# A change to a kernel

A Trainium2 kernel in raw Bass. Each change is traced through the code before it is run; then its result is given, and at the end why.

## The inputs

From the reference program:

~~~python
D_MODEL = 1024
BATCH = 1
SEQ = 256
DEPTH = 1
MLA_HEADS = 8
MLA_Q_RANK = 384
MLA_KV_RANK = 256
MLA_NOPE = 64
MLA_ROPE = 32
MLA_V = 64
ROPE_BASE = 10000.0
DIFF_HEADS = 4
DIFF_D = 64
IN_SPLITS = (MLA_Q_RANK, MLA_KV_RANK, MLA_ROPE,
             2 * DIFF_HEADS * DIFF_D, 2 * DIFF_HEADS * DIFF_D, DIFF_HEADS * 2 * DIFF_D)
IN_WIDTH = sum(IN_SPLITS)
IN_OFFSETS = tuple(int(v) for v in np.cumsum(IN_SPLITS)[:-1])
REL_BUCKETS = 32
REL_MAX_DIST = 128
MEM_LEN = 256
MEM_HEADS = 4
MEM_HEAD_DIM = D_MODEL // MEM_HEADS
D_FF = 2816
Q_BLOCK = 128
ALPHA = (2.0 * DEPTH) ** 0.25
BETA = (8.0 * DEPTH) ** -0.25
LN_EPS = 1e-5
RMS_EPS = 1e-6
DEPTH_2 = 2
HEAD_DIM = 64
N_HEADS = D_MODEL // HEAD_DIM
HEADS_A = (N_HEADS * 3) // 8
HEADS_B = N_HEADS // 4
HEADS_C = N_HEADS - HEADS_A - HEADS_B
D_A = HEADS_A * HEAD_DIM
D_B = HEADS_B * HEAD_DIM
D_C = HEADS_C * HEAD_DIM
D_MIX = D_A + D_B + D_C
D_PROJ = 2 * D_A + 2 * D_B + 3 * D_C
CONV_A_WIDTH = 31
CONV_C_WIDTH = 3
def setup_inputs(seed=0):
    out = dict(first_inputs(seed))
    for name, value in second_inputs(seed + 1).items():
        if name != "x":
            out[name + "_2"] = value
    for name, value in third_inputs(seed + 2).items():
        if name != "x":
            out[name + "_3"] = value
    return out
def setup_inputs(seed=0):
    import zlib
    import numpy as np
    out = dict(_drawn_inputs(seed))
    spreads = {}
    factors = {'q_norm_g': 8.0,
     'kv_norm_g': 8.0,
     'lam_q1': 3.017,
     'lam_k1': 4.56,
     'lam_q2': 2.973,
     'lam_k2': 4.108,
     'diff_norm_g': 3.338,
     'b_gate': 4.084,
     'norm1_g_3': 8.0,
     'q_norm_g_3': 8.0,
     'k_norm_g_3': 8.0,
     'conv_b_3': 8.0,
     'd_skip_3': 200.0,
     'ssd_norm_g_3': 8.0,
     'norm2_g_3': 8.0,
     'w_peer_q_3': 3.755,
     'peer_keys1_3': 3.769,
     'peer_keys2_3': 3.819,
     'peer_u_3': 4.098,
     'peer_v_3': 3.735}
    for name, (base, spread) in spreads.items():
        noise = np.random.default_rng([zlib.crc32(name.encode()), seed]).standard_normal(out[name].shape)
        drawn = base * np.exp(spread * noise) if base else spread * noise
        out[name] = __import__('jax').numpy.asarray(drawn.astype(out[name].dtype))
    for name, factor in factors.items():
        out[name] = (out[name] * factor).astype(out[name].dtype)
    return out
~~~

## The kernel

This version passes the check below. Parts that the changes do not touch are left out, as marked.

~~~python
import math
from contextlib import ExitStack
import numpy as np
import concourse.bass as bass
from concourse import mybir
from concourse.alu_op_type import AluOpType as ALU
F32 = mybir.dt.float32
F32R = mybir.dt.float32r
U32 = mybir.dt.uint32
ACT = mybir.ActivationFunctionType
AX = mybir.AxisListType
P = 128
D = 1024
SEQ = 256
NT = SEQ // P
KD = D // P
F = 2816
NF = F // P
RING = 4
PAIRS = 3
# ... lines 21 to 37 left out
NKEY = 128
class Stage:
    def __init__(self, kind, slot, tile, cols, ends, split, widths=(), nk=0):
        self.kind, self.slot, self.tile, self.cols, self.split = kind, slot, tile, cols, split
# ... lines 42 to 46 left out
def plan():
    stages = {}
    slot = tile = 0
# ... lines 50 to 52 left out
        slot, tile = slot + len(cols), tile + len(ends)
# ... lines 54 to 98 left out
    add("peer", "peer", [SLOT] * 2 * NKEY, [2 * NKEY] * 2, True)
# ... lines 100 to 137 left out
NA, NB = 24, 12
N0 = NA + NB
def peer_up(f):
    return f if f <= N0 else N0 + 1 + 3 * (f - N0 - 1) if f <= 2 * N0 else 4 * N0 + 1 + 2 * (f - 2 * N0 - 1)
def peer_down(f):
    if f < N0:
        return N0 + 1 + 3 * f + 2
    if f < 2 * N0:
        return N0 + 1 + 3 * (f - N0) + 1
    return 2 * NKEY - 1 if f == NKEY - 1 else 4 * N0 + 1 + 2 * (f - 2 * N0) + 1
def pack_stream(x):
# ... lines 149 to 151 left out
        slot, c0 = s.slot, 0
# ... lines 153 to 211 left out
    u = x["peer_u_3"][0].reshape(NKEY, NKEY, KD, P)
    v = x["peer_v_3"][0].reshape(NKEY, NKEY, D)
    for f in range(NKEY):
# ... lines 215 to 253 left out
def pack_diag(x):
    out = np.zeros((2, P, NDIAG, P), np.float32)
    r = np.arange(P)
    for l in range(2):
        for f in range(3):
            c = slice(f * P, (f + 1) * P)
# ... lines 260 to 288 left out
def build(nc, wstream, rows, mixrow, cols, diag, consts, relb, keys, x_tok, xT_in, memT_in, ws, out, tbuf):
    ctx = ExitStack()
    with ctx:
# ... lines 292 to 294 left out
        def S(name):
            if name not in sems:
                sems[name] = ctx.enter_context(nc.semaphore(name))
            return sems[name]
# ... lines 299 to 309 left out
        psum = ctx.enter_context(nc.psum_tensor("psum", [P, 8, HALF], F32))
# ... lines 311 to 349 left out
        class Splitter:
# ... lines 351 to 353 left out
            def one(self, o, turn=0):
                eng, s = self.eng, self.slots[o]
                w = COLS[s]
                raw, hi = ring[:, s % RING, 0:w], wpair[:, 0, o % PAIRS, 0:w]
                if self.high:
# ... lines 359 to 361 left out
                    eng.copy(hi, raw).then_inc(S("w_hi"), 1)
                else:
                    eng.wait_ge(S("w_hi"), o + 1 + LOOP * turn)
                    eng.tensor_tensor(wpair[:, 1, o % PAIRS, 0:w], raw, hi.bitcast(F32), ALU.subtract)\
# ... lines 366 to 379 left out
        def products(pe, out_, a, b, start, stop_, signal=None):
            terms = [(0, 0), (0, 1), (1, 0)] if len(a) == 2 else [(0, 0)]
            for n, (i, j) in enumerate(terms):
                last = n == len(terms) - 1
                mm = pe.matmul(out_, a[i], b[j], start=start and n == 0, stop=stop_ and last)
                if last and signal is not None:
# ... lines 386 to 390 left out
        def both_products(pe, b, a, k, signal):
            def upper(**kw):
                return pe.matmul(b.rearrange("p (a s) -> p a s", a=2), a[0], xpair[:, :, k, :], start=k == 0, **kw)
            def lower():
                return pe.matmul(b[:, 0:SEQ], a[1], xpair[:, 0, k, :], start=False, stop=False)
            if k < KD - 1:
                release(upper(stop=False))
                lower()
            else:
                release(lower())
                upper(stop=True).then_inc(S(signal), 1)
        def part(w, c):
            return [a[:, c] for a in w]
# ... lines 404 to 406 left out
        def hold(slot):
            held.append(slot)
# ... lines 409 to 443 left out
        def pe_tok(pe, name, src, ns=range(8)):
            s = STAGES[name]
            slot = ([s.slot] + s.ends)[ns[0]]
            for n, w in enumerate(s.widths):
# ... lines 448 to 453 left out
                for k0 in range(0, s.nk, kper):
# ... lines 455 to 458 left out
                    for t in range(NT):
                        for k in ks:
                            rhs = part(ws_, slice((k - k0) * w, (k - k0 + 1) * w))
# ... lines 462 to 464 left out
                    hold(slot)
                    slot += 1
        def pe_tok_piece(pe, name, src, i):
# ... lines 468 to 476 left out
            for t in range(NT):
                for k in ks:
                    end = k == s.nk - 1
                    products(pe, piece_bank(t), src(k, t), part(ws_, slice((k - ks[0]) * HALF, (k - ks[0] + 1) * HALF)),
                             k == 0, end, f"lin_done{t}" if end else None)
            hold(s.slot + i)
        def piece_bank(t):
            return psum[:, 2 + t, :]
        def pe_feat(pe, name, src, after=None, middle=None):
            s = STAGES[name]
            for n in range(s.ntile):
# ... lines 488 to 490 left out
                for t in range(2):
                    for j in range(2):
                        slot = s.slot + 4 * n + 2 * t + j
                        w = weights(pe, slot)
                        for k in range(KD):
                            x_part(pe, k)
                            products(pe, bank(g, t)[:, j * SEQ:(j + 1) * SEQ], part(w, slice(k * P, (k + 1) * P)),
                                     [x_[:, k, :] for x_ in src], k == 0, k == KD - 1,
                                     f"lin_done{t}" if j == 1 and k == KD - 1 else None)
                        hold(slot)
                    if t == 0 and middle is not None:
                        middle(n)
                if after is not None:
                    after(n)
        def pe_transpose(pe, name, srcs, ready=None):
            for i, group in enumerate(srcs):
                if ready is not None and i % ready[2] == 0:
# ... lines 508 to 540 left out
        def quarter(i):
            return slice(4 * (i % 2), 4 * (i % 2) + 4), tt(i // 2)
# ... lines 543 to 559 left out
            dve.tensor_tensor(to, frm, x_block(name, i, 0)[0].bitcast(F32), ALU.subtract)\
               .then_inc(S(f"tr_out{(Q[name] + i) % 2}"), 1)
        def dve_x(dve, name):
            for i in (0, 2, 1, 3) if name in NORMS else range(4):
                x_lo(dve, name, i)
        fresh = []
        def x_comes(name):
            fresh.append((name, 0))
        def x_part(pe, k):
            if not fresh:
                return
            name, i = fresh[0]
            step = 4 if name in NORMS else 2
            if k == step * i:
                if name == "ffn0":
                    pe.wait_ge(S("x0_lo"), i + 1)
                else:
                    q = Q[name] + i + (2 if step == 4 else 0)
                    pe.wait_ge(S(f"tr_out{q % 2}"), q // 2 + 1)
                fresh.pop()
                if step * (i + 1) < KD:
                    fresh.append((name, i + 1))
        def pe_ffn(pe, name):
            s = STAGES[name]
            n, f0 = NF, FT0[name]
            def up(f, i=0):
                if f + f0 >= 2:
                    pe.wait_ge(S("hid_out"), f0 + f - 1 + (LOOP // 3) * i)
                for j in range(2):
                    slot = s.slot + up_slot(f) + j
                    w = weights(pe, slot, i)
                    for k in range(KD):
                        x_part(pe, k)
                        both_products(pe, up_bank(f0 + f, j), part(w, slice(k * P, (k + 1) * P)), k,
                                      "up_done" if j == 0 else "hid_done")
                    hold(slot)
            def down(f, i=0):
                slot = s.slot + down_slot(f)
                w = weights(pe, slot, i)
                if f == 0:
                    wait_lin(pe, s.tile)
                pe.wait_ge(S("hid_out"), f0 + f + 1 + (LOOP // 3) * i)
                for nn in range(2):
                    for t in range(NT):
                        products(pe, bank(s.tile + nn, t), [hpair[:, a, (f0 + f) % 2, tt(t)] for a in (0, 1)],
                                 part(w, slice(nn * HALF, (nn + 1) * HALF)), f == 0, False,
                                 "down_done" if nn + t == 2 else None)
                hold(slot)
            body, head = LOOP // 3, 2
            turns = (n - head - 1) // body
            up(0)
            for f in range(head):
                up(f + 1)
                down(f)
            with pe.Fori(0, turns) as i:
                for f in range(head, head + body):
                    up(f + 1, i)
                    down(f, i)
            for f in range(head + turns * body, n - 1):
                up(f + 1)
                if f < n - 2:
                    down(f)
            pe_last_downs(pe, s, f0 + n - 2, [s.slot + down_slot(n - 2), s.slot + down_slot(n - 1)])
        def pe_last_downs(pe, s, h, slots):
            ws_ = []
            for t, nn, j in ((0, 0, 0), (0, 1, 0), (0, 0, 1), (0, 1, 1), (1, 0, 0), (1, 0, 1), (1, 1, 0), (1, 1, 1)):
                if (t, nn) == (0, 0):
                    ws_.append(weights(pe, slots[j]))
                    pe.wait_ge(S("hid_out"), h + j + 1)
                products(pe, bank(s.tile + nn, t), [hpair[:, a, (h + j) % 2, tt(t)] for a in (0, 1)],
                         part(ws_[j], slice(nn * HALF, (nn + 1) * HALF)), False, j == 1,
                         f"lin_done{t}" if j == 1 else None)
            for slot in slots:
                hold(slot)
        H0 = FT0["peer"]
        D0 = H0 - 2 * (H0 // NF)
        def pe_peer_up(pe, f, i=0, step=0, ks=range(KD)):
            s = STAGES["peer"]
            slot = s.slot + peer_up(f)
            if ks[0] == 0:
# ... lines 640 to 645 stand in the diff
                         [xpair[:, a, k, :] for a in (0, 1)], k == 0, k == KD - 1,
                         "hid_done" if k == KD - 1 else None)
            if ks[-1] == KD - 1:
                hold(slot)
        def pe_peer_down(pe, h, f, i=0, step=0):
            s = STAGES["peer"]
            slot = s.slot + peer_down(f)
            w = weights(pe, slot, i)
            pe.wait_ge(S("hid_out"), H0 + h + 1 + step * i)
            for nn in range(2):
                for t in range(NT):
                    products(pe, bank(s.tile + nn, t), [hpair[:, a, h % 2, tt(t)] for a in (0, 1)],
                             part(w, slice(nn * HALF, (nn + 1) * HALF)), h == 0, False,
                             "down_done" if nn + t == 2 else None)
            hold(slot)
        def pe_peer(pe):
            def round3(k, i=0):
                pe_peer_up(pe, N0 + 1 + k, i, 4)
                pe_peer_down(pe, 2 * k, N0 + k, i, 8)
                pe_peer_down(pe, 2 * k + 1, k, i, 8)
            def round2(f, i=0):
                pe_peer_up(pe, f + 1, i, 6)
                pe_peer_down(pe, f, f, i, 6)
            pe_peer_up(pe, N0)
            for k in range(4):
                round3(k)
            with pe.Fori(0, N0 // 4 - 2) as i:
                for k in range(4, 8):
                    round3(k, i)
            for k in range(N0 - 4, N0):
                round3(k)
            with pe.Fori(0, (NKEY - 2 - 2 * N0) // 6) as i:
                for f in range(2 * N0, 2 * N0 + 6):
                    round2(f, i)
            pe_peer_up(pe, NKEY - 1)
            s = STAGES["peer"]
            pe_last_downs(pe, s, H0 + NKEY - 2, [s.slot + peer_down(NKEY - 2), s.slot + peer_down(NKEY - 1)])
        def whole(f):
            return small[:, (f % 2) * SEQ:(f % 2 + 1) * SEQ]
        def gated(f):
            return small[:, 512 + (f % 2) * SEQ:512 + (f % 2 + 1) * SEQ]
        def loop_tiles(eng, split, name, step):
            n, per = NF, 3
            o = ORDER[STAGES[name].slot][1]
            body, head = LOOP // per, 2
            turns = (n - head - 1) // body
            def turn(f, i=0):
                step(f, i)
                if f < n - 1:
                    for k in range(per * (f + 1), per * (f + 2)):
                        split.one(o + k, i)
            split.to(o + per)
            for f in range(head):
                turn(f)
            with eng.Fori(0, turns) as i:
                for f in range(head, head + body):
                    turn(f, i)
            for f in range(head + turns * body, n):
                turn(f)
            split.at = o + per * n
            split.cover(name, more=1)
        def act_ffn(act, split, name):
            f0 = FT0[name]
            def step(f, i):
                i = (LOOP // 3) * i
                act.wait_ge(S("gate_add"), f0 + f + 1 + i)
                act.activation(gated(f0 + f), gated(f0 + f), ACT.Silu).then_inc(S("hid_act"), 1)
            loop_tiles(act, split, name, step)
        def dve_ffn(dve, split, name):
            f0 = FT0[name]
            d0 = f0 - 2 * (f0 // NF)
            def step(f, i):
                i = (LOOP // 3) * i
                h = f0 + f
                if h >= 2:
                    dve.wait_ge(S("hid_out"), h - 1 + i)
                dve.wait_ge(S("up_done"), h + 1 + i)
                b = up_bank(h, 0)
                dve.tensor_reduce(gated(h), b.rearrange("p (a s) -> p s a", a=2), AX.X, ALU.add).then_inc(S("gate_add"), 1)
                dve.wait_ge(S("hid_done"), h + 1 + i)
                b = up_bank(h, 1)
                dve.tensor_reduce(whole(h), b.rearrange("p (a s) -> p s a", a=2), AX.X, ALU.add).then_inc(S("up_add"), 1)
                dve.wait_ge(S("up_add"), h + 1 + i)
                dve.wait_ge(S("hid_act"), h + 1 + i)
                if f >= 2:
                    dve.wait_ge(S("down_done"), d0 + f - 1 + i)
                dve.tensor_tensor(whole(h), gated(h), whole(h), ALU.mult).then_inc(S("hid_whole"), 1)
                dve.wait_ge(S("hid_whole"), h + 1 + i)
                dve_halves(dve, h, whole(h), h + 1 + i)
            loop_tiles(dve, split, name, step)
        def dve_halves(dve, h, src, count):
            dve.tensor_copy(hpair[:, 0, h % 2, :], src).then_inc(S("hid_hi"), 1)
            dve.wait_ge(S("hid_hi"), count)
            dve.tensor_tensor(hpair[:, 1, h % 2, :], src, hpair[:, 0, h % 2, :].bitcast(F32), ALU.subtract)\
# ... lines 740 to 762 stand in the diff
            with act.Fori(0, N0 // 4 - 2) as i:
                for k in range(4, 8):
                    round3(k, i)
            for k in range(N0 - 4, N0):
                round3(k, 0, 3 if k < N0 - 1 else 2)
            round2(2 * N0)
            turns = (NKEY - 3 - 2 * N0) // 6
            with act.Fori(0, turns) as i:
                for f in range(2 * N0 + 1, 2 * N0 + 7):
                    round2(f, i)
            for f in range(2 * N0 + 1 + 6 * turns, NKEY - 1):
# ... lines 774 to 783 stand in the diff
                if h >= 2:
                    dve.wait_ge(S("down_done"), D0 + h - 1 + hi * i)
                dve.tensor_tensor(whole(h), gated(f), weight(f + step * i), ALU.mult).then_inc(S("hid_whole"), 1)
                dve.wait_ge(S("hid_whole"), whole_count(k) + wi * i)
                dve_halves(dve, h, whole(h), H0 + h + 1 + hi * i)
            def early_tile(k, i, wi):
                h = 2 * k + 1
                if h >= 2:
                    dve.wait_ge(S("down_done"), D0 + h - 1 + 8 * i)
                if k < NA:
                    src = ga[:, bass.ds(k + 4 * i, 1), :].rearrange("p o s -> p (o s)")
                else:
                    src = whole(h)
                    g = gb[:, bass.ds(k - NA + 4 * i, 1), :].rearrange("p o s -> p (o s)")
                    dve.tensor_tensor(src, g, weight(k + 4 * i), ALU.mult).then_inc(S("hid_whole"), 1)
                    dve.wait_ge(S("hid_whole"), whole_count(k) + 1 + wi * i)
# ... lines 800 to 814 stand in the diff
            for k in range(3):
                round3(k)
            with dve.Fori(0, NA // 4 - 1) as i:
                for k in range(3, 7):
                    round3(k, i)
            with dve.Fori(0, NB // 4 - 1) as i:
                for k in range(NA - 1, NA + 3):
                    round3(k, i)
            for k in range(N0 - 5, N0 - 1):
                round3(k)
            for j in range(2):
                split.one(o + N0 + 4 + 3 * (N0 - 1) + j)
            turns = (NKEY - 2 - 2 * N0) // 6
            with dve.Fori(0, turns) as i:
                for f in range(2 * N0, 2 * N0 + 6):
                    round2(f, i)
            for f in range(2 * N0 + 6 * turns, NKEY):
                round2(f, 0, 2 if f < NKEY - 2 else NKEY - 1 - f)
        NORMS = ["ln1", "ln2", "ln3", "ln4", "n1_0", "mix_0", "n2_0", "n1_1", "mix_1", "n2_1", "final", "norm1",
                 "norm2"]
        RMS = [n for n in NORMS if not n.startswith("ln")]
        hn = region(26624, NT, D)
        def row_of(name):
            return par[:, ROW[name] % 2, :]
        def wait_row(eng, name):
            m = ROW[name]
            eng.wait_ge(S(f"row{m % 2}"), 16 * (m // 2 + 1))
        BEFORE_FFN = ["ln3", "n1_0", "n2_0", "n1_1", "n2_1"]
        LAYER = ["ln1", "ln2", "ln3", "ln4"]
        SOURCE = {"n2_0": "wout0", "n2_1": "wout1", "mix_0": "ffn2", "mix_1": "ffn4", "n1_1": "ffn3", "final": "ffn5",
                  "norm2": "wo3"}
        BEFORE = {"n1_0": "ln4", "norm1": "final"}
        def halves(h):
            return slice(h * HALF, (h + 1) * HALF)
        class Rows:
            def __init__(self, dve, chain, stage, scale):
                self.dve, self.chain, self.s, self.scale = dve, chain, STAGES[stage], scale
            def add(self, t, h):
                r = res[:, t, halves(h)]
                self.dve.wait_ge(S(f"lin_done{t}"), self.s.tile + h + 1)
                self.dve.scalar_tensor_tensor(out=r, in0=bank(self.s.tile + h, t), scalar=self.scale, in1=r, op0=ALU.mult,
                                              op1=ALU.add).then_inc(S(f"lin_out{t}"), 1)
            def added(self, t, h=1):
                self.dve.wait_ge(S(f"lin_out{t}"), self.s.tile + h + 1)
            def stats(self, t, h):
                self.added(t, h)
                self.chain.mark(self.dve.bn_stats(bst[:, t, 6 * h:6 * h + 6], res[:, t, halves(h)]))
            def spread(self, t, eps):
                self.chain.wait()
                self.chain(self.dve.bn_aggr(mv[:, t, :], bst[:, t, :]))
                self.dve.tensor_scalar(ms[:, t:t + 1], mv[:, t, 1:2], eps, None, ALU.add).then_inc(S("norm_ms"), 1)
            def rstd(self, name, t):
                self.dve.wait_ge(S("norm_sd"), 2 * NORMS.index(name) + t + 1)
                self.chain(self.dve.reciprocal(rstd[:, t:t + 1], sd[:, t:t + 1]))
            def rms(self, name, t, h, dst):
                self.dve.scalar_tensor_tensor(out=dst[:, t, halves(h)], in0=res[:, t, halves(h)],
                                              scalar=rstd[:, t:t + 1], in1=row_of(name)[:, halves(h)], op0=ALU.mult,
                                              op1=ALU.mult).then_inc(S("normed"), 1)
            def layer(self, name, t, h):
                r, row = res[:, t, halves(h)], row_of(name)
                self.chain(self.dve.scalar_tensor_tensor(out=r, in0=r, scalar=mv[:, t, 0:1], in1=row[:, halves(h)],
                                                         op0=ALU.subtract, op1=ALU.mult))
                self.dve.scalar_tensor_tensor(out=r, in0=r, scalar=rstd[:, t:t + 1], in1=row[:, D:][:, halves(h)],
                                              op0=ALU.mult, op1=ALU.add).then_inc(S("normed"), 1)
            def normed(self, name, t, h=1):
                self.dve.wait_ge(S("normed"), 4 * NORMS.index(name) + 2 * t + h + 1)
            def row_used(self, name):
                self.normed(name, 1)
                self.dve.nop().then_inc(S("row_used"), 1)
        def dve_rms(dve, rows, name, joint):
            wait_row(dve, name)
            rows.add(0, 0)
            rows.add(*((0, 1) if joint else (1, 0)))
            rows.add(*((1, 0) if joint else (0, 1)))
            rows.add(1, 1)
            rows.added(0)
            rows.rstd(name, 0)
            rows.rms(name, 0, 0, hn)
            rows.rms(name, 0, 1, hn)
            dve_rms_last(dve, rows, name)
        def dve_rms_last(dve, rows, name):
            rows.added(1)
            rows.rstd(name, 1)
            rows.rms(name, 1, 0, hn)
            rows.rms(name, 1, 1, hn)
            for i in (0, 2, 1, 3):
                x_lo(dve, name, i)
            rows.row_used(name)
        def dve_layer(dve, rows, name, eps, joint):
            wait_row(dve, name)
            rows.add(0, 0)
            if not joint:
                rows.add(1, 0)
# ... lines 908 to 924 left out
        def act_sqrt(act, name):
            i = NORMS.index(name)
            act.activation(spare, eps_col, ACT.Sqrt)
            for t in range(NT):
                one = slice(t, t + 1)
# ... lines 930 to 962 left out
        def conv(eng, chain, pad, acc, tiles, upto, taps, w0, b0=None):
            for k in range(upto):
                for f in tiles:
                    w = pcol[:, w0 + f * taps + k:w0 + f * taps + k + 1]
                    src = pad[:, f, k:k + SEQ]
                    if k == 0 and b0 is not None:
# ... lines 969 to 990 left out
        def pe_attn(pe, a, piece=lambda i: None):
            n, u = a.units, a.u0
            for i in range(n + 2):
                if i < n:
                    if u + i >= 2:
                        pe.wait_ge(S("att_exp" if a.bias is None else "att_max"), u + i - 1)
                        if a.bias is None:
# ... lines 998 to 1031 left out
        def act_attn(act, a, amid=lambda i: None, behind=lambda i: None):
            n, u = a.units, a.u0
            for i in range(n + 1):
                if i < n:
# ... lines 1036 to 1041 left out
                    for e in range(2):
                        src = lbuf(i)[:, e, 0:w] if a.bias is not None else psum[:, 4 + i % 2, e * SEQ:e * SEQ + w]
# ... lines 1044 to 1056 left out
        def dve_attn(dve, chain, a, put, amid=lambda i: None, behind=lambda i: None):
            n, u = a.units, a.u0
            for i in range(n + 2):
                if i < n:
# ... lines 1061 to 1065 left out
                    if a.bias is None:
                        chain(dve.tensor_reduce(nmax[:, i % 4, :], sc, AX.X, ALU.max))
                        dve.tensor_scalar(nmax[:, i % 4, :], nmax[:, i % 4, :], -a.scale, None,
                                          ALU.mult).then_inc(S("att_max"), 1)
                    else:
                        a.bias(dve, chain, i, sc, lbuf(i)[:, :, 0:w])
                        dve.tensor_reduce(nmax[:, i % 4, :], lbuf(i)[:, :, 0:w], AX.X, ALU.max,
# ... lines 1073 to 1151 left out
        sc3 = region(4096, NT, 16, NKEY)
        sc3b = region(8192, NT, 16, NKEY)
# ... lines 1154 to 1172 left out
        wexp = region(0, SEQ, NKEY - NA)
        ga = region(SEQ * (NKEY - NA), NA, SEQ)
# ... lines 1175 to 1181 left out
        def d_at(h):
            i = QD_ORDER.index(h)
            return slice(64 * (i % 2), 64 * (i % 2) + 64), i // 2
# ... lines 1185 to 1187 left out
        def m_at(h):
            return slice(64 * (h % 2), 64 * (h % 2) + 64)
        def tt(t):
            return slice(t * P, (t + 1) * P)
# ... lines 1192 to 1304 left out
        def _(pe):
            X = [xpair[:, a] for a in (0, 1)]
            def xt(k, t):
                return [x_[:, k, tt(t)] for x_ in X]
# ... lines 1309 to 1319 left out
            pe_feat(pe, "qkd", X)
# ... lines 1321 to 1355 left out
            pe_feat(pe, "memq", X)
# ... lines 1357 to 1365 left out
            for l in range(2):
# ... lines 1367 to 1371 left out
                pe_feat(pe, f"cina{l}", X)
                pe_tok(pe, f"bin{l}", xt)
                pe_feat(pe, f"cinb{l}", X)
# ... lines 1375 to 1404 left out
                def wout(js):
# ... lines 1406 to 1415 left out
                    for j in js:
                        hold(st_out.slot + j)
# ... lines 1418 to 1464 left out
            pe_feat(pe, "xbc", X, middle=xs_groups)
# ... lines 1466 to 1523 left out
            for k in range(16):
# ... lines 1525 to 1530 left out
                for nn in range(2):
                    for t in range(NT):
                        products(pe, bank(s.tile + nn, t), [xpair[:, a, k % 8, tt(t)] for a in (0, 1)],
                                 part(w, halves(nn)), k == 0, False)
                hold(s.slot + k)
# ... lines 1536 to 1538 left out
            for nn in range(2):
                for t in range(NT):
                    for j in range(2):
                        products(pe, bank(s.tile + nn, t), [xpair[:, a, 6 + j, tt(t)] for a in (0, 1)],
                                 part(w[j], halves(nn)), False, j == 1, f"lin_done{t}" if j == 1 else None)
            for k in (14, 15):
                hold(s.slot + k)
# ... lines 1546 to 1566 left out
            pe_feat(pe, "pq", X, scores)
# ... lines 1568 to 1591 left out
        def _(act):
# ... lines 1593 to 1635 left out
            def gate_sigmoid(n):
                act.wait_ge(S("gate_sum"), n + 1)
                c = slice(n * D, (n + 1) * D)
# ... lines 1639 to 1703 left out
            for n in range(s.ntile):
                split.cover("qkv", n)
                c = slice(n * HALF, (n + 1) * HALF)
# ... lines 1707 to 1824 left out
            def early(f):
                act.wait_ge(S("hid_done"), H0 + f + 1)
                to = ga[:, f, :] if f < NA else gb[:, f - NA, :]
                act.activation(to, psum[:, 4 + f % 2, 0:SEQ], ACT.Gelu).then_inc(S("hid_act"), 1)
# ... lines 1829 to 1863 left out
        def _(dve):
# ... lines 1865 to 1897 left out
            for j in range(2):
                chain(dve.tensor_tensor(rt[:, 0:64], mixp[:, 768 + 128 * j:832 + 128 * j],
                                        mixp[:, 832 + 128 * j:896 + 128 * j], ALU.mult))
                chain(dve.tensor_reduce(lam[:, j:j + 1], rt[:, 0:64], AX.X, ALU.add))
# ... lines 1902 to 1953 left out
            def gate_out(n, b):
                g = STAGES["gate"].tile + n
                c = slice(n * HALF, (n + 1) * HALF)
# ... lines 1957 to 1990 left out
            for t in range(NT):
                chain.mark(dve.tensor_reduce(gst[:, 4 * t:4 * t + 4], mix[:, t, 0:512].rearrange("p (h d) -> p h d", h=4),
                                             AX.X, ALU.add))
# ... lines 1994 to 2010 left out
            for name in ("upm", "upd"):
                s = STAGES[name]
                dve.wait_ge(S("gate_ready"), 1 + (name == "upd"))
                for n in range(2):
                    split.cover(name, n)
                    for t in range(NT):
                        c = slice(n * HALF, (n + 1) * HALF)
# ... lines 2018 to 2074 left out
            for l in range(2):
# ... lines 2076 to 2129 left out
                layer_stats(lambda t: buv[:, t, 256:512], slice(8, 10), "v_ms")
                split.step()
                layer_rows(lambda t: buv[:, t, 256:512], vtok, lnab[:, 768:1024], lnab[:, 1024:1280], slice(8, 10), "v_sd")
# ... lines 2133 to 2173 left out
                layer_stats(lambda t: psum[:, 4 + t, 0:384], slice(12, 14), "a_ms")
                layer_rows(lambda t: psum[:, 4 + t, 0:384], atok, lnab[:, 0:384], lnab[:, 384:768], slice(12, 14), "a_sd")
# ... lines 2176 to 2208 left out
            for n in range(s.ntile):
# ... lines 2210 to 2213 left out
                if 0 <= m < 4:
                    for t in range(NT):
                        dve.wait_ge(S("qk_sq"), 2 * m + t + 1)
                        chain.mark(dve.tensor_reduce(
                            tiny[:, 0, 32 * t + 8 * m:32 * t + 8 * m + 8],
                            sq3[:, t, m * HALF:(m + 1) * HALF].rearrange("p (h d) -> p h d", d=64), AX.X, ALU.add))
# ... lines 2220 to 2265 left out
            for n in range(2):
                for t in range(NT):
                    c = slice(n * HALF, (n + 1) * HALF)
# ... lines 2269 to 2299 left out
            for t in range(NT):
                c = slice(32 * t, 32 * t + 32)
# ... lines 2302 to 2305 left out
            def skip_term(m):
                wait_tr(dve, Q["xs"] + 2 * m + 2)
                c = slice(m * HALF, (m + 1) * HALF)
# ... lines 2309 to 2395 left out
            for b in range(4):
                c = slice(b * HALF, (b + 1) * HALF)
# ... lines 2398 to 2418 left out
            for n in range(2):
                for t in range(NT):
                    c = slice(n * HALF, (n + 1) * HALF)
# ... lines 2422 to 2510 left out
            for half, rank in enumerate((caf, cbf)):
# ... lines 2512 to 2517 left out
                chain(dve.tensor_reduce(sel[:, half].rearrange("p t s -> p (t s)"),
                                        picks.rearrange("p a t h k -> p (t h k) a"), AX.X, ALU.add))
            dve.wait_ge(S("top_exp"), 1)
            chain(dve.tensor_reduce(gsm, cv, AX.X, ALU.add))
# ... lines 2522 to 2530 left out
            def onehots(n):
                if n >= 2:
                    dve.wait_ge(S("w_done"), n - 1)
                for j in range(4):
                    tok = slice(n * 4 + j, n * 4 + j + 1)
# ... lines 2536 to 2545 left out
            dve.wait_ge(S("hid_act"), H0 + NA)
# ... lines 2547 to 2564 left out
def kernel(**inputs):
# ... lines 2566 to 2568 left out
    arrays = {
# ... lines 2570 to 2576 left out
        "keys": np.ascontiguousarray(np.stack([x["peer_keys1_3"][0], x["peer_keys2_3"][0]], axis=1)
                                     .transpose(3, 0, 1, 2).reshape(P, 2 * PEER_H, NKEY)),
# ... lines 2579 to 2591 left out
~~~

## The check

Each version is built for the chip and then run in the instruction-level simulator with its race detector on. The run must end, and the outputs must be finite and agree with the reference within bounds. A version can fail by a data race, a semaphore race, a deadlock, NaN or inf, wrong values, a read of memory that it has not written, or a refusal by the build. The simulator fills memory that was never written with NaN and refuses most reads of bytes that still belong to an earlier tile.

## Change 1, to the kernel above

~~~diff
--- before.py
+++ after.py
@@ -640,6 +640,11 @@
                 pe.wait_ge(S("hid_act"), H0 + f - 1 + step * i)
                 weights(pe, slot, i)
             w = [wpair[:, a, ORDER[slot][1] % PAIRS] for a in (0, 1)]
+            if f >= N0:
+                for k in range(KD):
+                    both_products(pe, psum[:, 4 + f % 2, :], part(w, slice(k * P, (k + 1) * P)), k, "hid_done")
+                hold(slot)
+                return
             for k in ks:
                 x_part(pe, k)
                 products(pe, psum[:, 4 + f % 2, 0:SEQ], part(w, slice(k * P, (k + 1) * P)),
@@ -740,23 +745,19 @@
                .then_inc(S("hid_out"), 1)
         def act_peer(act, split):
             o = ORDER[STAGES["peer"].slot][1]
-            def gelu(f, read, i=0, step=0):
-                act.wait_ge(S("hid_done"), H0 + f + 1 + step * i)
-                if read is not None:
-                    act.wait_ge(S("hid_out"), read)
-                act.activation(gated(f), psum[:, 4 + f % 2, 0:SEQ], ACT.Gelu).then_inc(S("hid_act"), 1)
-            def consumed(f):
-                return H0 + 2 * (f - 2 - N0) + 1 if f < 2 * N0 + 2 else H0 + f - 1
+            def gelu(f, i=0, step=0):
+                act.wait_ge(S("gate_add"), H0 + f - N0 + 1 + step * i)
+                act.activation(gated(f), gated(f), ACT.Gelu).then_inc(S("hid_act"), 1)
             def round3(k, i=0, slots=3):
                 f = N0 + 1 + k
-                gelu(f, consumed(f) + 8 * i if k > 0 else None, i, 4)
+                gelu(f, i, 4)
                 for j in range(slots):
                     split.one(o + N0 + 4 + 3 * k + j, i)
             def round2(f, i=0, slots=2):
-                gelu(f + 1, consumed(f + 1) + 6 * i, i, 6)
+                gelu(f + 1, i, 6)
                 for j in range(slots):
                     split.one(o + 4 * N0 + 1 + 2 * (f + 1 - 2 * N0) + j, i)
-            gelu(N0, None)
+            gelu(N0)
             split.to(o + N0 + 4)
             for k in range(4):
                 round3(k)
@@ -774,10 +775,19 @@
                 round2(f, 0, 2 if f < NKEY - 2 else 1)
         def dve_peer(dve, split):
             o = ORDER[STAGES["peer"].slot][1]
+            def consumed(f):
+                return H0 + 2 * (f - 2 - N0) + 1 if f < 2 * N0 + 2 else H0 + f - 1
             def whole_count(k):
                 return H0 + k + 1 + (max(0, k - NA) if k < N0 else NB)
             def weight(f):
                 return wexp[:, :, bass.ds(f - NA, 1)].rearrange("p s o -> p (s o)")
+            def up_sum(k, i, hi, step):
+                f = N0 + k
+                dve.wait_ge(S("hid_done"), H0 + f + 1 + step * i)
+                if k >= 2:
+                    dve.wait_ge(S("hid_out"), consumed(f) + hi * i)
+                dve.tensor_reduce(gated(f), psum[:, 4 + f % 2, :].rearrange("p (a s) -> p s a", a=2), AX.X, ALU.add)\
+                   .then_inc(S("gate_add"), 1)
             def fresh_tile(k, h, i, wi, hi, step):
                 f = N0 + k
                 dve.wait_ge(S("hid_act"), H0 + f + 1 + step * i)
@@ -800,15 +810,18 @@
                 dve_halves(dve, h, src, H0 + h + 1 + 8 * i)
             def round3(k, i=0):
                 wi = 4 if k + 1 < NA else 8
+                up_sum(k + 1, i, 8, 4)
                 for j in range(2):
                     split.one(o + N0 + 4 + 3 * k + j, i)
                 fresh_tile(k + 1, 2 * k + 2, i, wi, 8, 4)
                 early_tile(k + 1, i, wi)
                 split.one(o + N0 + 6 + 3 * k, i)
             def round2(f, i=0, slots=2):
+                up_sum(f - N0, i, 6, 6)
                 fresh_tile(f - N0, f, i, 6, 6, 6)
                 for j in range(slots):
                     split.one(o + 4 * N0 + 1 + 2 * (f + 1 - 2 * N0) + j, i)
+            up_sum(0, 0, 0, 0)
             split.to(o + N0 + 4)
             fresh_tile(0, 0, 0, 0, 0, 0)
             early_tile(0, 0, 0)
~~~

### Trace

1. The hunks in order.
- `pe_peer_up`: for `f >= N0` (36), `both_products` fills all 512 columns of PSUM bank `4 + f % 2`, signals `hid_done`, holds the slot and returns.
- `act_peer`: `gelu` waits on `gate_add >= H0 + f - N0 + 1 + step*i` and works in place on `gated(f)`. The waits on `hid_done` and on `hid_out` (`consumed`) leave ACT.
- `dve_peer`, first part: `consumed` moves here. The new `up_sum(k, i, hi, step)` waits on `hid_done`, and on `hid_out` for k >= 2, reduces the two bank halves into `gated(f)` and increments `gate_add`.
- `dve_peer`, second part: `round3(k)` begins with `up_sum(k + 1, i, 8, 4)`, `round2(f)` begins with `up_sum(f - N0, i, 6, 6)`, and `up_sum(0, 0, 0, 0)` stands before `split.to(o + N0 + 4)`.

2. PE arithmetic. Does the bank hold the right sums? At k = 0, `upper` has `start=True` over 512 columns: hi*hi in 0:256 and hi*lo in 256:512. `lower` then adds lo*hi to 0:256 with `start=False`. By the Trainium skill's PSUM page, `first_mm` clears the bits of the whole bank, then sets those of the written columns, so `lower` accumulates. The output is 512 fp32, exactly one bank. At k = 7 `upper(stop=True).then_inc` is issued last, and the skill's TensorE page says matmuls complete in program order, so `hid_done` covers `lower` too. The reduce `"p (a s) -> p s a"` adds the halves, giving the same three terms as `products`.

3. The dropped `x_part`. It acts only while `fresh` is non-empty. The up tiles below N0 use the same `xpair` through the branch that still calls `x_part(pe, k)` for every k, so `fresh` should be empty by f = 36. The emission site of those early tiles is left out.

4. Bank reuse. PE waits on `hid_act >= H0 + f - 1`, meaning gelu(f-2) is complete. For f >= 38 gelu(f-2) follows `gate_add`, which follows the DVE reduce of that bank. For f = 36 and 37 the previous readers are `early(34)` and `early(35)`, which increment `hid_act` themselves. The overwrite is ordered.

5. Reuse of `gated(f)`. `up_sum(2)`, f = 38, waits on `hid_out >= consumed(38) = H0 + 1`, the halves of h = 0, made from `gated(36)`. In the loops the count moves by 8 for four k, matching two h per k. In round2, f = 74 gives `H0 + 73`, the tile h = 72. These increments stand earlier on DVE, so the waits can be met. VectorE reading PSUM, with fp32 output in SBUF, is legal.

6. Count base of `gate_add`. Each FFN tile raises it once at `f0 + f + 1`, so H0 is the printed starting value. `up_sum(k)` makes it `H0 + k + 1`, and gelu(N0 + k) waits for that value. These agree.

7. First trip. Does `up_sum(0)` before `split.to(o + 40)` starve PE of slot 36? That needs DVE to have split slot 36 earlier, and those lines are left out. ACT's old code likewise ran `gelu(N0)` before its own `split.to`, so the high half was ready; the DVE position is undecided here.

8. Middle trip, k = 10. DVE enters `round3(10)` with slots through 39 + 30 = 69 split. `up_sum(11)` needs up(47), slot 37 + 30 = 67, which is ready. PE's earlier downs need h up to 19, made by `fresh_tile(9)`, `early_tile(9)` and earlier ones; they were finished in DVE's round 8. ACT's `round3(10)` runs gelu(47), released by `up_sum(11)`, then splits 70, 71, 72. DVE then splits 70 and 71 behind `w_hi`. Here the reduce precedes the DVE split that depends on ACT, so the trip runs.

9. Last round3, the boundary. The DVE loops cover k = 0..2, then 3..22 (`NA // 4 - 1` = 5 turns of four), 23..30 (two turns), then `range(N0 - 5, N0 - 1)` = 31..34. The last is `round3(34)`, whose reduce is `up_sum(35)`, f = 71. `gate_add` has then had increments for k = 0..35 and stands at H0 + 36.

Next on DVE come
`for j in range(2): split.one(o + N0 + 4 + 3 * (N0 - 1) + j)`, that is slots 145 and 146. Only afterwards does the `Fori` start with `round2(72)`, whose first act is `up_sum(36)`.

10. ACT at the same place. Its rounds go to k = 35: `for k in range(N0 - 4, N0): round3(k, 0, 3 if k < N0 - 1 else 2)`. `round3(34)` splits 142, 143, 144. `round3(35)` first runs `gelu(72)`, which waits on `gate_add >= H0 + 72 - 36 + 1 = H0 + 37`. Only then does it run `split.one(o + 145)` and `split.one(o + 146)`.

11. Question: can DVE pass `split.one(o + 145)` without ACT? Its low branch says `eng.wait_ge(S("w_hi"), o + 1 + LOOP * turn)`, here with argument o + 145 and turn 0, so it needs the high copy of that very slot. `w_hi` rises once per copy in `eng.copy(hi, raw).then_inc(S("w_hi"), 1)`, and ACT has made copies only through o + 144. ACT waits for `gate_add` H0 + 37, whose increment is `up_sum(36)`, placed after the DVE wait. Neither engine can advance. No other printed line increments `gate_add` here.

12. Did the old order hide this? Old `gelu(72)` needed `hid_done` of up(72) (slot 142, already split) and `hid_out >= H0 + 2*34 + 1`, which `fresh_tile(34)` supplied in DVE's `round3(33)`. ACT could reach slot 145 without a new DVE instruction. The new wait creates the cycle.

13. Remaining place, round2 itself: `up_sum(f - N0)` comes before `fresh_tile` and the splits, and ACT's `round2(f)` runs gelu(f + 1) before the slots that DVE's `round2(f)` splits. DVE's `round2(72)` would split 147 and 148 (`4*N0 + 1 + 2*(73 - 72)` = 147); ACT makes those after gelu(73), which needs `up_sum(37)` from DVE's `round2(73)`. The same inversion repeats through this section.

14. Weighing. The arithmetic, bank reuse and `gated` reuse hold. The wait cycle at slot 145 is independent of timing: ACT is stuck on `gate_add` H0 + 37 and DVE on `w_hi` o + 146, each behind the other. Step 7 could only make a hang earlier. The forecast is a deadlock.

Verdict before the run: it deadlocks (chance of passing: 3 in 100).

### Result

The version deadlocked.

~~~text
DeadlockException: Deadlock detected!
simulate(): machine quiescent with 40 timeline(s) still parked — deadlock:
  core 0 I-12433: parked on SemWait { wait: SyncWait { sync_type: semaphore, id: 105, ant_name: Some("w_lo"), wait_mode: sem_ge_reg, wait_value: None, wait_reg: Some("PE_tmp_12430") }, receive_overhead_ns: 29 }
  core 
~~~

## Trying a fix

Steps 9 to 11 and 13 name the cycle. The cut message shows only PE's `w_lo` wait through `PE_tmp_12430`, likely slot 145 in the first `round2` `Fori`. Every DVE sum must precede the splits that ACT makes after its gelu; at `up_sum(0)`, slot 36 must be split first.

~~~diff
--- before.py
+++ after.py
@@ -777,5 +777,5 @@
             o = ORDER[STAGES["peer"].slot][1]
             def consumed(f):
-                return H0 + 2 * (f - 2 - N0) + 1 if f < 2 * N0 + 2 else H0 + f - 1
+                return H0 + 2 * (f - 2 - N0) + 1 if f < 2 * N0 + 1 else H0 + f - 1
             def whole_count(k):
                 return H0 + k + 1 + (max(0, k - NA) if k < N0 else NB)
@@ -818,8 +818,10 @@
                 split.one(o + N0 + 6 + 3 * k, i)
             def round2(f, i=0, slots=2):
-                up_sum(f - N0, i, 6, 6)
+                if f < NKEY - 1:
+                    up_sum(f + 1 - N0, i, 6, 6)
                 fresh_tile(f - N0, f, i, 6, 6, 6)
                 for j in range(slots):
                     split.one(o + 4 * N0 + 1 + 2 * (f + 1 - 2 * N0) + j, i)
+            split.to(o + N0 + 1)
             up_sum(0, 0, 0, 0)
             split.to(o + N0 + 4)
@@ -836,4 +838,5 @@
             for k in range(N0 - 5, N0 - 1):
                 round3(k)
+            up_sum(N0, 0, 0, 0)
             for j in range(2):
                 split.one(o + N0 + 4 + 3 * (N0 - 1) + j)
~~~

`up_sum(36)` now frees `gelu(72)` before slots 145 and 146; each `round2(f)` frees `gelu(f + 1)` before its slots, and f = 127 adds no sum. Starting the second branch of `consumed` at f = 73 gives H0 + 72, already supplied, and steps by six correctly. The risks are the left-out body of `split.to`, likely a no-op when already past slot 36, and any left-out use of columns 256:512 of banks 4 and 5. A pass is likely. Chance of passing: 85 in 100.

The patched version passed the check.

The run confirms that the whole patch passes in the simulator; the patched version was not run on a chip. It cures the fault: the sum for f + 1 now stands before DVE's dependent splits. Nothing of the change is undone, and `round3` already had that order. `split.to(o + N0 + 1)` guesses at left-out lines. The `consumed` edit repeats protection that `fresh_tile`'s `hid_whole` wait gives. No run tested either hunk alone.

## Why change 1 failed

Two in-order queues that each wait for an increment queued behind the other's wait stop at any timing; the rule comes from the code. Before the change, ACT's gelu took its input straight from PE, so no DVE sum stood between it and ACT's high copies. A chip would hang too, since no timing breaks the cycle; the Trainium skill's hang page lists unsatisfiable semaphore waits as a cause (not run).

The trace in hindsight. The forecast was right, and steps 9 to 11 decided it; their counts hold. Steps 3 and 7 rested on left-out lines. The patched version keeps the branch without `x_part`, so the simulator's pass settles step 3 there; the chip is not run. It splits through slot 36 before `up_sum(0, 0, 0, 0)`, so its pass does not settle whether the order in step 7 would have starved PE. Step 13 is a second instance of the same fault, and the patched version removes it by summing f + 1 first. Step 12 holds: `consumed(72)` was H0 + 69, given by h = 68 in `round3(33)`.

To carry over. When a reduction moves to an engine that also shares paired split work with the consumer, walk both queues at every section boundary: each sum must be issued before the first split whose partner copy stands behind that sum's consumer.
